# A change to a kernel

A Trainium2 kernel in Tile. Each change is traced through the code before it is run; then its result is given, and at the end why.

## The inputs

From the reference program:

~~~python
D_MODEL = 2048
BATCH = 1
SEQ = 256
DEPTH = 1
CHUNK = 64
CONV_W = 3
D_CONV = D_MODEL
N_HEADS = 16
N_KV_HEADS = 4
HEAD_DIM = 128
GROUP = N_HEADS // N_KV_HEADS
D_ATTN = N_HEADS * HEAD_DIM
D_KV = N_KV_HEADS * HEAD_DIM
IDX_HEADS = 16
IDX_DIM = 64
IDX_W_SCALE = (IDX_HEADS * IDX_DIM) ** -0.5
TOPK_MAX = 256
Q_BLOCK = 128
D_FF = 5632
ALPHA = (2.0 * DEPTH) ** 0.25
BETA = (8.0 * DEPTH) ** -0.25
LN_EPS = 1e-5
N_MOD = 6
_IN_SIZES = (D_CONV, D_CONV, D_CONV,
             D_ATTN, D_KV, D_KV,
             IDX_HEADS * IDX_DIM, IDX_DIM, IDX_HEADS,
             D_MODEL, D_MODEL)
D_IN = sum(_IN_SIZES)
kernel_name = "hybrid_shortconv_dsa_convffn_deepnorm_adaln"
_first_inputs = setup_inputs
_narrow_inputs = setup_inputs
~~~

The reference program's inputs, by name, type and shape:

~~~text
x: float32 [1, 256, 2048]
c: float32 [1, 2048]
w_cond: float32 [1, 2048, 12288]
b_cond: float32 [1, 12288]
w_in: float32 [1, 2048, 14416]
conv_a: float32 [1, 3, 2048]
idx_kn_g: float32 [1, 64]
idx_kn_b: float32 [1, 64]
w_a: float32 [1, 2048, 2048]
w_b: float32 [1, 2048, 2048]
w_o: float32 [1, 2048, 2048]
ln1_g: float32 [1, 2048]
ln1_b: float32 [1, 2048]
w_up: float32 [1, 2048, 11264]
conv_f: float32 [1, 3, 5632]
w_down: float32 [1, 5632, 2048]
ln2_g: float32 [1, 2048]
ln2_b: float32 [1, 2048]
~~~

## The kernel

This version passes the check below. Lines that stand in the diff are not repeated here, as marked.

~~~python
from contextlib import ExitStack
import numpy as np
import concourse.bass as bass
import concourse.tile as tile
from concourse import mybir
from concourse._compat import with_exitstack
from concourse.masks import make_identity
F32 = mybir.dt.float32
F32R = mybir.dt.float32r
AF = mybir.ActivationFunctionType
ALU = mybir.AluOpType
AX = mybir.AxisListType
P = 128
D = 2048
S = 256
KB = D // P
NT = S // P
G4 = 4
DFF = 5632
NFF = DFF // P
FF1 = 24
HEADS, KVH, HD = 16, 4, 128
IH, IDIM = 16, 64
TOPK = 64
CHUNK = 64
EPS = 1e-5
ALPHA = 2.0 ** 0.25
LOGIT_SCALE = HD ** -0.5
IDX_SCALE = (IH * IDIM) ** -0.5
# ... lines 30 to 37 stand in the diff
    PSUM = bass.MemoryType.PSUM
    const = ctx.enter_context(tc.tile_pool(name="const", bufs=1))
    wts = ctx.enter_context(tc.tile_pool(name="wts", bufs=1))
    acts = ctx.enter_context(tc.tile_pool(name="acts", bufs=1))
    tmp = ctx.enter_context(tc.tile_pool(name="tmp", bufs=1))
    psum = ctx.enter_context(tc.tile_pool(name="psum", bufs=1, space=PSUM))
    def row(ap, n0, n):
        return bass.AP(tensor=ap.tensor, offset=ap.offset + n0, ap=[[0, P], [1, n]])
    def act(name, dt=F32):
        return acts.tile([P, G4, S], dt, tag="act", bufs=25, name=name)
    def bank(name):
        return psum.tile([P, 512], F32, tag="mm", bufs=5, name=name)
    def abank(name):
        return psum.tile([P, 512], F32, tag="at", bufs=3, name=name)
    def raw(src, width=D):
        r = wts.tile([P, D], F32, tag="raw", bufs=4, name="raw")
        nc.sync.dma_start(r[:, :width], src)
        return r
    def unit(src, width=D):
        r = raw(src, width)
        hi = wts.tile([P, D], F32R, tag="hi", bufs=3, name="hi")
        nc.scalar.copy(hi[:, :width], r[:, :width])
        lo = wts.tile([P, D], F32R, tag="lo", bufs=3, name="lo")
        nc.vector.tensor_sub(lo[:, :width], r[:, :width], hi[:, :width].bitcast(F32))
        return hi, lo
    def split(hi, lo, x):
        nc.scalar.copy(hi, x)
        nc.vector.tensor_sub(lo, x, hi.bitcast(F32))
    class Split:
        def __init__(self, name, n=KB):
            self.name, self.hi, self.lo, self.n = name, [], [], n
        def parts(self, b):
            g, i = divmod(b, G4)
            if g == len(self.hi):
# ... lines 72 to 113 stand in the diff
    def cond(p, k):
        r = raw(t["w_cond"][p * KB + k])
        nc.vector.scalar_tensor_tensor(
            r, r, 1.0, c_b, op0=ALU.mult, op1=ALU.mult, accum_out=mod[:, p, k:k + 1])
        one = 0.0 if p in (0, 3) else 1.0
        nc.vector.tensor_scalar(
            mod[:, p, k:k + 1], mod[:, p, k:k + 1], bcond[:, p, k:k + 1], one,
            op0=ALU.add, op1=ALU.add)
    later = [(p, k) for p in (2, 3, 4, 5) for k in range(KB)]
    credit = [0.0]
    def background(rate):
        credit[0] += rate
        while credit[0] >= 1.0 and later:
# ... lines 127 to 231 stand in the diff
            per = 512 // nk
            lg = act("lg").rearrange("p a b -> p (a b)")[:, :4 * nk].rearrange("p (a b) -> p a b", a=4)
            for h0 in range(0, 4, per):
                ps = abank("lg")
                for i in range(per):
                    nc.tensor.matmul(
                        ps[:, i * nk:(i + 1) * nk], q[g][:, h0 + i, n * P:(n + 1) * P],
                        kT[:, g, :nk], start=True, stop=True)
                nc.vector.scalar_tensor_tensor(
                    lg[:, h0:h0 + per, :], ps.rearrange("p (a b) -> p a b", a=per), LOGIT_SCALE,
                    off[n][:, None, :].to_broadcast([P, per, nk]), op0=ALU.mult, op1=ALU.add)
            mx = tmp.tile([P, 4], F32, tag="mx", bufs=2, name="mx")
            nc.vector.tensor_reduce(mx, lg, axis=AX.X, op=ALU.max, negate=True)
            sm = tmp.tile([P, 4], F32, tag="sm", bufs=2, name="sm")
            for i in range(4):
                nc.scalar.activation(lg[:, i, :], lg[:, i, :], AF.Exp, bias=mx[:, i:i + 1],
                                     accum_out=sm[:, i:i + 1])
            nc.vector.reciprocal(sm, sm)
            for i in range(4):
                nc.vector.tensor_scalar_mul(lg[:, i, :], lg[:, i, :], sm[:, i:i + 1])
            po = abank("o")
            for k in range(n + 1):
                ps = abank("pT")
                for i in range(4):
                    nc.tensor.transpose(ps[:, i * P:(i + 1) * P], lg[:, i, k * P:(k + 1) * P], ident)
                pT = tmp.tile([P, 512], F32, tag="rl", bufs=3, name="pT")
                nc.scalar.copy(pT, ps)
# ... lines 259 to 362 stand in the diff
        nc.sync.dma_start(gr[:, 1, :], row(t["ln1_b"], c * 512, 512))
# ... lines 364 to 395 stand in the diff
                else:
# ... lines 397 to 410 stand in the diff
def _rows(w):
# ... lines 412 to 429 stand in the diff
        "w_b": _columns(a["w_b"][0]),
        "w_o": _rows(a["w_o"][0]),
        "ln1_cols": np.stack([a["ln1_g"][0], a["ln1_b"][0]]).reshape(2, KB, P).transpose(2, 0, 1),
        "ln1_g": a["ln1_g"][0],
        "ln1_b": a["ln1_b"][0],
        "w_up": _columns(a["w_up"][0]),
        "conv_f": a["conv_f"][0].reshape(3, NFF, P).transpose(2, 1, 0),
        "w_down": _rows(a["w_down"][0]),
        "ln2_g": a["ln2_g"][0],
        "ln2_b": a["ln2_b"][0],
    }
def build(shapes):
    import concourse.bacc as bacc
# ... lines 443 to 449 stand in the diff
    from concourse.bass_utils import run_bass_kernel_spmd
    arrays = {n: np.ascontiguousarray(v) for n, v in _layout({k: np.asarray(v) for k, v in inputs.items()}).items()}
    nc = build({n: v.shape for n, v in arrays.items()})
    r = run_bass_kernel_spmd(nc, [{f"in_{n}": v for n, v in arrays.items()}], core_ids=[0])
    return r.results[0]["out"].reshape(1, S, D)
~~~

## The check

Each version is built for the chip and then run in the instruction-level simulator with its race detector on. The run must end, and the outputs must be finite and agree with the reference within bounds. A version can fail by a data race, a semaphore race, a deadlock, NaN or inf, wrong values, a read of memory that it has not written, or a refusal by the build. The simulator fills memory that was never written with NaN and refuses most reads of bytes that still belong to an earlier tile. Tile gives a tile its slot at its first write; tiles of one tag take their slots in the order in which the code first writes them, while other ready work may be reordered; a deadlock over slots is found when the kernel is built. The race detector takes semaphore waits and drains, with what follows from them, as order. Queue order serves between TensorE's matmuls and transposes, except in the row-tile case below; on another engine it does not order a compute instruction's write after an earlier compute instruction's read, whatever the distance. It also counts as data races, when nothing orders them, two engines on one PSUM bank and 32-partition quadrant, reads included; two matmuls from different row tiles of one tiling mode into one bank and quadrant; and two Pool instructions in which different Q7 cores both read or both write the same 16 partitions, the cores being counted from each operand's start partition. A wait on an engine's compute instruction covers its earlier compute instructions. Most reads of SBUF or PSUM bytes last written under another tensor's name are refused, padding included.

## Change 1, to the kernel above

~~~diff
--- before.py
+++ after.py
@@ -30,8 +30,10 @@
 NEG = -3.0e38
 TAKEN = -3.3e38
 OFF = -1.0e37
+NSEG = 16
+SEGS = ((0, 2, 0, 8, 512), (2, 4, 0, 8, 512), (0, 4, 8, 16, 512), (4, 10, 0, 16, 256), (10, 16, 0, 16, 256))
 C_B, C_C, C_H, C_Q, C_K, C_V, C_QI, C_KI, C_GA, C_GB = (
-    0, 2048, 4096, 6144, 8192, 8704, 9216, 10240, 10240, 12288)
+    0, 2048, 4096, 6144, 8192, 8704, 9216, 10240, 10320, 12368)
 @with_exitstack
 def hybrid_block(ctx: ExitStack, tc: tile.TileContext, t, out):
     nc = tc.nc
@@ -72,42 +74,44 @@
                 self.hi.append(act(f"{self.name}h{g}", F32R))
                 self.lo.append(act(f"{self.name}l{g}", F32R))
             return self.hi[g][:, i, :], self.lo[g][:, i, :]
-    def wstat(ps, w, x, m=P):
-        hi, lo = w
+    def wstat(pss, ws, x, m=P):
         for k in range(KB):
             xh, xl = x.parts(k)
-            wh, wl = hi[:, k * m:(k + 1) * m], lo[:, k * m:(k + 1) * m]
-            nc.tensor.matmul(ps, wh, xh, start=k == 0, stop=False)
-            nc.tensor.matmul(ps, wh, xl, start=False, stop=False)
-            nc.tensor.matmul(ps, wl, xh, start=False, stop=k == KB - 1)
-    def xstat(ps, w, x, b0, first, last):
-        hi, lo = w
-        for i in range(G4):
-            xh, xl = x.parts(b0 + i)
-            wh, wl = hi[:, i * 512:(i + 1) * 512], lo[:, i * 512:(i + 1) * 512]
-            a, z = first and i == 0, last and i == G4 - 1
-            for n in range(NT):
-                s = slice(n * P, (n + 1) * P)
-                nc.tensor.matmul(ps[n], xh[:, s], wh, start=a, stop=False)
-                nc.tensor.matmul(ps[n], xh[:, s], wl, start=False, stop=False)
-                nc.tensor.matmul(ps[n], xl[:, s], wh, start=False, stop=z)
+            for ps, (hi, lo) in zip(pss, ws):
+                wh, wl = hi[:, k * m:(k + 1) * m], lo[:, k * m:(k + 1) * m]
+                nc.tensor.matmul(ps, wh, xh, start=k == 0, stop=False)
+                nc.tensor.matmul(ps, wh, xl, start=False, stop=False)
+                nc.tensor.matmul(ps, wl, xh, start=False, stop=k == KB - 1)
+    def xstat(ps, ws, x, b0, first, last):
+        for n in range(NT):
+            s = slice(n * P, (n + 1) * P)
+            for j, (hi, lo) in enumerate(ws):
+                for i in range(G4):
+                    xh, xl = x.parts(b0 + j * G4 + i)
+                    wh, wl = hi[:, i * 512:(i + 1) * 512], lo[:, i * 512:(i + 1) * 512]
+                    a = first and j == 0 and i == 0
+                    z = last and j == len(ws) - 1 and i == G4 - 1
+                    nc.tensor.matmul(ps[n], xh[:, s], wh, start=a, stop=False)
+                    nc.tensor.matmul(ps[n], xh[:, s], wl, start=False, stop=False)
+                    nc.tensor.matmul(ps[n], xl[:, s], wh, start=False, stop=z)
+    def groups(n, last):
+        return [(g, 1) for g in range(n)] if not last else [(g, 1) for g in range(n - 3)] + [(n - 3, 3)]
+    def row_of(cols, dst):
+        for g in range(4):
+            ps = abank("row")
+            for i in range(4):
+                k = 4 * g + i
+                nc.tensor.transpose(ps[:, i * P:(i + 1) * P], cols[:, k:k + 1].to_broadcast([P, P]), ident)
+            nc.scalar.copy(dst[g], ps)
+    c_col = const.tile([P, KB], F32)
+    nc.sync.dma_start(c_col, t["c"])
+    nc.scalar.activation(c_col, c_col, AF.Silu)
+    ident = const.tile([P, P], F32)
+    make_identity(nc, ident)
     c_b = tmp.tile([P, D], F32, tag="row", name="c_b")
-    nc.sync.dma_start(c_b, row(t["c"], 0, D))
-    nc.scalar.activation(c_b, c_b, AF.Silu)
+    row_of(c_col, [c_b[:, g * 512:(g + 1) * 512] for g in range(4)])
     bcond = const.tile([P, 6, KB], F32)
     nc.sync.dma_start(bcond, t["b_cond"])
-    ident = const.tile([P, P], F32)
-    make_identity(nc, ident)
-    conv_a = const.tile([P, KB, 3], F32)
-    nc.sync.dma_start(conv_a, t["conv_a"])
-    conv_f = const.tile([P, NFF, 3], F32)
-    nc.sync.dma_start(conv_f, t["conv_f"])
-    ln1 = const.tile([P, 2, KB], F32)
-    nc.sync.dma_start(ln1, t["ln1_cols"])
-    idx_gb = const.tile([P, 2, 2], F32)
-    nc.vector.memset(idx_gb, 0.0)
-    for j in range(2):
-        nc.sync.dma_start(idx_gb[64 * j:64 * j + 64, j, :], t["idx_gb"])
     mhalf = const.tile([P, 1], F32)
     nc.vector.memset(mhalf, -0.5)
     mod = const.tile([P, 6, KB], F32)
@@ -127,105 +131,185 @@
             credit[0] -= 1.0
             cond(*later.pop(0))
     u = Split("u")
-    for g in range(KB // G4):
-        xt = act(f"xt{g}")
-        nc.sync.dma_start(xt, t["x_t"][g])
-        for i in range(G4):
-            k = g * G4 + i
-            cond(0, k)
-            cond(1, k)
-            nc.vector.tensor_scalar(
-                xt[:, i, :], xt[:, i, :], mod[:, 1, k:k + 1], mod[:, 0, k:k + 1],
-                op0=ALU.mult, op1=ALU.add)
-            split(*u.parts(k), xt[:, i, :])
+    xt = {}
+    def modulated(k):
+        g, i = divmod(k, G4)
+        if i == 0:
+            xt[g] = act(f"xt{g}")
+            nc.sync.dma_start(xt[g], t["x_t"][g])
+        cond(0, k)
+        cond(1, k)
+        nc.vector.tensor_scalar(
+            xt[g][:, i, :], xt[g][:, i, :], mod[:, 1, k:k + 1], mod[:, 0, k:k + 1],
+            op0=ALU.mult, op1=ALU.add)
+        split(*u.parts(k), xt[g][:, i, :])
     def proj(c0, name):
         ps = bank(name)
-        wstat(ps[:, :S], unit(t["w_in"][c0]), u)
+        wstat([ps[:, :S]], [unit(t["w_in"][c0])], u)
         return ps
-    kw = tmp.tile([P, S], F32, tag="t1k", bufs=4, name="kw")
-    ps = bank("kw")
-    wstat(ps[:80, :S], unit(t["w_ki"], KB * 80), u, 80)
-    nc.scalar.copy(kw[:80], ps[:80, :S])
-    qi = [act(f"qi{g}") for g in range(2)]
-    for j in range(8):
-        ps = proj((C_QI) // P + j, "qi")
-        nc.scalar.copy(qi[j // 4][:, j % 4, :], ps[:, :S])
-    kT = act("kT")
-    for j in range(KVH):
-        ps = proj(C_K // P + j, "k")
-        nc.scalar.copy(kT[:, j, :], ps[:, :S])
-    q = []
-    for j in range(HEADS):
-        if j % G4 == 0:
-            q.append(act(f"q{j}"))
-        ps = proj(C_Q // P + j, "q")
-        nc.scalar.copy(q[-1][:, j % 4, :], ps[:, :S])
-        if j == 7:
-            vt = acts.tile([P, NT, 512], F32, tag="act", bufs=25, name="v")
-            pv = [bank("v0"), bank("v1")]
-            for g in range(4):
-                xstat(pv, unit(t["w_v"][g]), u, g * G4, g == 0, g == 3)
-            for n in range(NT):
-                nc.scalar.copy(vt[:, n, :], pv[n])
-    zz = tmp.tile([P, 2, P], F32, tag="t1k", bufs=4, name="zz")
-    nc.vector.memset(zz, 0.0)
-    kiT = tmp.tile([P, 2, S], F32, tag="kiT", name="kiT")
-    wi = tmp.tile([P, NT, IH], F32, tag="wi", name="wi")
+    qi, kT, q = [act(f"qi{g}") for g in range(2)], act("kT"), [act(f"q{g}") for g in range(4)]
+    vt = acts.tile([P, NT, 512], F32, tag="act", bufs=25, name="v")
+    cc, ch = [act(f"cc{g}") for g in range(4)], [act(f"ch{g}") for g in range(4)]
+    dst = qi + [kT, vt] + q + cc + ch
+    assert len(dst) == NSEG
+    def flat(x):
+        return x.rearrange("p a b -> p (a b)")
+    def seg_blocks(ps, w, k, i, n, c, first, last):
+        hi, lo = w
+        xh, xl = u.parts(k)
+        a = slice(i * n + c * P, i * n + (c + 1) * P)
+        nc.tensor.matmul(ps, hi[:, a], xh, start=first, stop=False, skip_group_check=True)
+        nc.tensor.matmul(ps, hi[:, a], xl, start=False, stop=False, skip_group_check=True)
+        nc.tensor.matmul(ps, lo[:, a], xh, start=False, stop=last, skip_group_check=True)
+    def seg_tokens(ps, w, k0, k1, n):
+        hi, lo = w
+        for m in range(NT):
+            s = slice(m * P, (m + 1) * P)
+            for k in range(k0, k1):
+                xh, xl = u.parts(k)
+                a = slice((k - k0) * n, (k - k0 + 1) * n)
+                nc.tensor.matmul(ps[m], xh[:, s], hi[:, a], start=k == k0, stop=False)
+                nc.tensor.matmul(ps[m], xh[:, s], lo[:, a], start=False, stop=False)
+                nc.tensor.matmul(ps[m], xl[:, s], hi[:, a], start=False, stop=k == k1 - 1)
+    done = [0]
+    def ahead(k):
+        while done[0] < k:
+            modulated(done[0])
+            done[0] += 1
+    def seg_unit(sg, j, w, ps):
+        k0, k1, u0, _, n = SEGS[sg]
+        if dst[u0 + j * n // 512] is vt:
+            f = [ps[0], ps[1]] if n == 512 else [ps[0][:, :256], ps[0][:, 256:]]
+            seg_tokens(f, w, k0, k1, n)
+            return
+        for c in range(n // P):
+            for k in range(k0, k1):
+                seg_blocks(ps[c // 2][:, c % 2 * S:(c % 2 + 1) * S], w, k, k - k0, n, c, k == k0, k == k1 - 1)
+    def seg_end(sg, j, ps):
+        k0, _, u0, _, n = SEGS[sg]
+        x = dst[u0 + j * n // 512]
+        for h, p in enumerate(ps):
+            if n == 256 and x is vt:
+                y, p = x[:, :, j % 2 * 256:(j % 2 + 1) * 256], p.rearrange("p (a b) -> p a b", a=2)
+            else:
+                b = h if n == 512 else j % 2
+                y = flat(x)[:, b * 512:(b + 1) * 512]
+            if k0 == 0:
+                nc.scalar.copy(y, p)
+            else:
+                nc.vector.tensor_add(y, y, p)
+    def segment(sg, to, each=None, lead=0):
+        k0, k1, u0, u1, n = SEGS[sg]
+        num = (u1 - u0) * 512 // n
+        start = max(done[0], k1)
+        if lead:
+            ws, pss = [], [[bank("s"), bank("s")] for _ in range(lead)]
+            for k in range(k0, k1):
+                ahead(k + 1)
+                if k < lead:
+                    ws.append(unit(t[f"w_s{sg}"][k], (k1 - k0) * n))
+                for j in range(lead):
+                    if j < len(ws):
+                        for kk in range(k0 if j == len(ws) - 1 else k, k + 1):
+                            for c in range(n // P):
+                                seg_blocks(pss[j][c // 2][:, c % 2 * S:(c % 2 + 1) * S], ws[j], kk, kk - k0, n, c,
+                                           kk == k0 and c % 2 == 0, kk == k1 - 1)
+        ahead(k1)
+        for j in range(num):
+            if j < lead:
+                ps = pss[j]
+            else:
+                w = unit(t[f"w_s{sg}"][j], (k1 - k0) * n)
+                ps = [bank("s") for _ in range(n // 256)]
+                seg_unit(sg, j, w, ps)
+            seg_end(sg, j, ps)
+            ahead(start + (to - start) * (j + 1) // num)
+            if each:
+                each(j)
+    segment(0, 4, lead=2)
+    segment(1, 6)
+    segment(2, 10)
+    conv_a = const.tile([P, KB, 3], F32)
+    nc.sync.dma_start(conv_a, t["conv_a"])
+    conv_f = const.tile([P, NFF, 3], F32)
+    nc.sync.dma_start(conv_f, t["conv_f"])
+    ln1 = const.tile([P, 2, KB], F32)
+    nc.sync.dma_start(ln1, t["ln1_cols"])
+    idx_gb = const.tile([P, 2, 2], F32)
+    nc.vector.memset(idx_gb, 0.0)
+    for j in range(2):
+        nc.sync.dma_start(idx_gb[64 * j:64 * j + 64, j, :], t["idx_gb"])
+    def conv3(dst, x, w):
+        nc.scalar.activation(dst, x[:, 0:S], AF.Copy, scale=w[:, 0:1])
+        for j in (1, 2):
+            nc.vector.scalar_tensor_tensor(
+                dst, x[:, j:j + S], w[:, j:j + 1], dst, op0=ALU.mult, op1=ALU.add)
+    def padded():
+        x = tmp.tile([P, S + 2], F32, tag="pad", bufs=2, name="pad")
+        nc.gpsimd.memset(x[:, 0:2], 0.0)
+        return x
+    def t1k(name):
+        return tmp.tile([P, S], F32, tag="t1k", bufs=4, name=name)
+    off = []
     def rstd(dst, var):
         nc.vector.tensor_scalar_add(dst, var, EPS)
         nc.gpsimd.tensor_tensor(dst, dst, mhalf, op=ALU.pow)
-    for n in range(NT):
-        s = slice(n * P, (n + 1) * P)
-        ps = abank("kwT")
-        nc.tensor.transpose(ps[:, :80], kw[:80, s], ident[:80, :80])
-        nc.scalar.activation(wi[:, n, :], ps[:, 64:80], AF.Copy, scale=IDX_SCALE)
-        st = tmp.tile([P, 6], F32, tag="st6", bufs=2, name="st")
-        mv = tmp.tile([P, 2], F32, tag="mv", bufs=2, name="mv")
-        rs = tmp.tile([P, 1], F32, tag="rs", bufs=2, name="rs")
-        nc.vector.bn_stats(st, ps[:, :64])
-        nc.vector.bn_aggr(mv, st)
-        rstd(rs, mv[:, 1:2])
-        for j in range(2):
-            nc.vector.tensor_scalar(
-                zz[:, j, 64 * j:64 * j + 64], ps[:, :64], mv[:, 0:1], rs,
-                op0=ALU.subtract, op1=ALU.mult)
-        pz = abank("kiT")
-        for j in range(2):
-            nc.tensor.transpose(pz[:, j * P:(j + 1) * P], zz[:, j, :], ident)
-            nc.vector.tensor_scalar(
-                kiT[:, j, s], pz[:, j * P:(j + 1) * P], idx_gb[:, j, 0:1], idx_gb[:, j, 1:2],
-                op0=ALU.mult, op1=ALU.add)
-    off = []
-    for n in range(NT):
-        nk = (n + 1) * P
-        per = 512 // nk
-        sc = tmp.tile([P, S], F32, tag="sc", bufs=2, name="sc")[:, :nk]
-        for h0 in range(0, IH, per):
-            ps = abank("dots")
-            for i in range(per):
-                h = h0 + i
-                nc.tensor.matmul(
-                    ps[:, i * nk:(i + 1) * nk], qi[h // 8][:, h // 2 % 4, n * P:(n + 1) * P],
-                    kiT[:, h % 2, :nk], start=True, stop=True)
-            rl = tmp.tile([P, 512], F32, tag="rl", bufs=3, name="rl")
-            nc.scalar.activation(rl, ps, AF.Relu)
-            for i in range(per):
-                h = h0 + i
-                r = rl[:, i * nk:(i + 1) * nk]
-                if h == 0:
-                    nc.vector.tensor_scalar_mul(sc, r, wi[:, n, 0:1])
-                else:
-                    nc.vector.scalar_tensor_tensor(
-                        sc, r, wi[:, n, h:h + 1], sc, op0=ALU.mult, op1=ALU.add)
-        nc.vector.memset(sc[:CHUNK, nk - CHUNK:], NEG)
-        m8 = tmp.tile([P, 8], F32, tag="m8", bufs=2, name="m8")
-        for _ in range(TOPK // 8):
-            nc.vector.max(m8, sc)
-            nc.vector.match_replace(sc, m8, sc, TAKEN)
-        nc.vector.tensor_scalar(sc, sc, TAKEN, OFF, op0=ALU.not_equal, op1=ALU.mult)
-        off.append(sc)
+    def indexer():
+        zz = tmp.tile([P, 2, P], F32, tag="t1k", bufs=4, name="zz")
+        nc.vector.memset(zz, 0.0)
+        kiT = tmp.tile([P, 2, S], F32, tag="kiT", name="kiT")
+        wi = tmp.tile([P, NT, IH], F32, tag="wi", name="wi")
+        for n in range(NT):
+            s = slice(n * P, (n + 1) * P)
+            ps = abank("kwT")
+            nc.tensor.transpose(ps[:, :80], kw[:80, s], ident[:80, :80])
+            nc.scalar.activation(wi[:, n, :], ps[:, 64:80], AF.Copy, scale=IDX_SCALE)
+            st = tmp.tile([P, 6], F32, tag="st6", bufs=2, name="st")
+            mv = tmp.tile([P, 2], F32, tag="mv", bufs=2, name="mv")
+            rs = tmp.tile([P, 1], F32, tag="rs", bufs=2, name="rs")
+            nc.vector.bn_stats(st, ps[:, :64])
+            nc.vector.bn_aggr(mv, st)
+            rstd(rs, mv[:, 1:2])
+            for j in range(2):
+                nc.vector.tensor_scalar(
+                    zz[:, j, 64 * j:64 * j + 64], ps[:, :64], mv[:, 0:1], rs,
+                    op0=ALU.subtract, op1=ALU.mult)
+            pz = abank("kiT")
+            for j in range(2):
+                nc.tensor.transpose(pz[:, j * P:(j + 1) * P], zz[:, j, :], ident)
+                nc.vector.tensor_scalar(
+                    kiT[:, j, s], pz[:, j * P:(j + 1) * P], idx_gb[:, j, 0:1], idx_gb[:, j, 1:2],
+                    op0=ALU.mult, op1=ALU.add)
+        for n in range(NT):
+            nk = (n + 1) * P
+            per = 512 // nk
+            sc = tmp.tile([P, S], F32, tag="sc", bufs=2, name="sc")[:, :nk]
+            for h0 in range(0, IH, per):
+                ps = abank("dots")
+                for i in range(per):
+                    h = h0 + i
+                    nc.tensor.matmul(
+                        ps[:, i * nk:(i + 1) * nk], qi[h // 8][:, h // 2 % 4, n * P:(n + 1) * P],
+                        kiT[:, h % 2, :nk], start=True, stop=True)
+                rl = tmp.tile([P, 512], F32, tag="rl", bufs=3, name="rl")
+                nc.scalar.activation(rl, ps, AF.Relu)
+                for i in range(per):
+                    h = h0 + i
+                    r = rl[:, i * nk:(i + 1) * nk]
+                    if h == 0:
+                        nc.vector.tensor_scalar_mul(sc, r, wi[:, n, 0:1])
+                    else:
+                        nc.vector.scalar_tensor_tensor(
+                            sc, r, wi[:, n, h:h + 1], sc, op0=ALU.mult, op1=ALU.add)
+            nc.vector.memset(sc[:CHUNK, nk - CHUNK:], NEG)
+            m8 = tmp.tile([P, 8], F32, tag="m8", bufs=2, name="m8")
+            for _ in range(TOPK // 8):
+                nc.vector.max(m8, sc)
+                nc.vector.match_replace(sc, m8, sc, TAKEN)
+            nc.vector.tensor_scalar(sc, sc, TAKEN, OFF, op0=ALU.not_equal, op1=ALU.mult)
+            off.append(sc)
     o = []
-    for g in range(KVH):
+    def attend(g):
         og = act(f"o{g}")
         for n in range(NT):
             nk = (n + 1) * P
@@ -259,104 +343,116 @@
                 nc.tensor.matmul(po, vt[:, k, g * P:(g + 1) * P], pT, start=k == 0, stop=k == n)
             nc.scalar.copy(og[:, :, n * P:(n + 1) * P], po.rearrange("p (a b) -> p a b", a=4))
         o.append(og)
-    def conv3(dst, x, w):
-        nc.scalar.activation(dst, x[:, 0:S], AF.Copy, scale=w[:, 0:1])
-        for j in (1, 2):
-            nc.vector.scalar_tensor_tensor(
-                dst, x[:, j:j + S], w[:, j:j + 1], dst, op0=ALU.mult, op1=ALU.add)
-    def padded():
-        x = tmp.tile([P, S + 2], F32, tag="pad", bufs=2, name="pad")
-        nc.gpsimd.memset(x[:, 0:2], 0.0)
-        return x
-    def t1k(name):
-        return tmp.tile([P, S], F32, tag="t1k", bufs=4, name=name)
+    segment(3, 16)
+    kw = tmp.tile([P, S], F32, tag="t1k", bufs=4, name="kw")
+    ps = bank("kw")
+    wstat([ps[:80, :S]], [unit(t["w_ki"], KB * 80)], u, 80)
+    nc.scalar.copy(kw[:80], ps[:80, :S])
+    def meanwhile(j):
+        background(0.25)
+        if j == 7:
+            indexer()
+        if j in (11, 13, 15, 17):
+            attend((j - 11) // 2)
+        if j >= 24:
+            for b in (2 * (j - 24), 2 * (j - 24) + 1):
+                x = padded()
+                y = cc[b // 4][:, b % 4, :]
+                nc.vector.tensor_mul(x[:, 2:], y, ch[b // 4][:, b % 4, :])
+                conv3(y, x, conv_a[:, b, :])
+    segment(4, 16, meanwhile)
     ya = Split("ya")
     for j in range(KB):
-        pc = proj(C_C // P + j, "cc")
-        cc = t1k("cc")
-        nc.scalar.copy(cc, pc[:, :S])
-        ph = proj(C_H // P + j, "ch")
-        x = padded()
-        nc.vector.tensor_mul(x[:, 2:], cc, ph[:, :S])
-        y = t1k("y")
-        conv3(y, x, conv_a[:, j, :])
-        pb = proj(C_B // P + j, "cb")
+        y = cc[j // 4][:, j % 4, :]
+        pb = proj(j, "cb")
         nc.vector.tensor_mul(y, y, pb[:, :S])
         split(*ya.parts(j), y)
-        background(1.1)
+        background(0.75)
     ma = [act(f"ma{g}") for g in range(KB // G4)]
     for j in range(KB):
-        pg = proj(C_GA // P + j, "ga")
+        pg = proj(KB + j, "ga")
         sg = t1k("sg")
         nc.scalar.activation(sg, pg[:, :S], AF.Sigmoid)
+        background(0.42)
         pa = bank("a")
-        wstat(pa[:, :S], unit(t["w_a"][j]), ya)
+        wstat([pa[:, :S]], [unit(t["w_a"][j])], ya)
         nc.vector.tensor_mul(ma[j // 4][:, j % 4, :], sg, pa[:, :S])
-        background(1.1)
+        background(0.42)
     yb = Split("yb")
     for k in range(KB):
         split(*yb.parts(k), o[k // 4][:, k % 4, :])
     mg = Split("mg")
     for j in range(KB):
-        pg = proj(C_GB // P + j, "gb")
+        pg = proj(2 * KB + j, "gb")
         sg = t1k("sg")
         nc.scalar.activation(sg, pg[:, :S], AF.Sigmoid)
+        background(0.42)
         pb = bank("b")
-        wstat(pb[:, :S], unit(t["w_b"][j]), yb)
+        wstat([pb[:, :S]], [unit(t["w_b"][j])], yb)
         m = t1k("m")
         nc.vector.tensor_mul(m, sg, pb[:, :S])
         nc.vector.tensor_add(m, m, ma[j // 4][:, j % 4, :])
         split(*mg.parts(j), m)
-        background(2.0)
-    def row_of(p):
-        r = tmp.tile([P, D], F32, tag="row", name=f"row{p}")
-        for g in range(4):
-            ps = abank("row")
-            for i in range(4):
-                k = 4 * g + i
-                nc.tensor.transpose(ps[:, i * P:(i + 1) * P],
-                                    mod[:, p, k:k + 1].to_broadcast([P, P]), ident)
-            nc.scalar.copy(r[:, g * 512:(g + 1) * 512], ps)
-        return r
-    gm = row_of(2)
+        background(0.42)
+    gm = [flat(x)[:, h * 512:(h + 1) * 512] for x in (act("gm"), act("gm")) for h in range(2)]
+    row_of(mod[:, 2, :], gm)
     v = []
+    ab = const.tile([P, 2, KB], F32)
+    nc.vector.tensor_mul(ab[:, 0, :], ln1[:, 0, :], mod[:, 4, :])
+    nc.vector.tensor_mul(ab[:, 1, :], ln1[:, 1, :], mod[:, 4, :])
+    nc.vector.tensor_add(ab[:, 1, :], ab[:, 1, :], mod[:, 3, :])
+    u2 = Split("u2")
     st = tmp.tile([P, NT, 4, 6], F32, tag="stats", bufs=1, name="st1")
+    def moments(st, n):
+        mv = tmp.tile([P, 2], F32, tag="mv", bufs=2, name="mv")
+        rs = tmp.tile([P, 1], F32, tag="rs", bufs=2, name="rs")
+        nc.vector.bn_aggr(mv, st[:, n].rearrange("p a b -> p (a b)"))
+        rstd(rs, mv[:, 1:2])
+        return mv[:, 0:1], rs
+    def modulated2(n):
+        s = slice(n * P, (n + 1) * P)
+        mean, rs = moments(st, n)
+        off = tmp.tile([P, 1], F32, tag="nmr", bufs=2, name="nmr")
+        nc.vector.scalar_tensor_tensor(off, mean, -1.0, rs, op0=ALU.mult, op1=ALU.mult)
+        for g in range(KB // G4):
+            y = v[g][:, n, :]
+            nc.scalar.activation(y, y, AF.Identity, scale=rs, bias=off)
+            ps = abank("zT")
+            x = tmp.tile([P, G4, P], F32, tag="rl", bufs=3, name="u2")
+            for i in range(G4):
+                nc.tensor.transpose(ps[:, i * P:(i + 1) * P], y[:, i * P:(i + 1) * P], ident)
+            for i in range(G4):
+                k = g * G4 + i
+                if i < 3:
+                    nc.vector.tensor_scalar(
+                        x[:, i, :], ps[:, i * P:(i + 1) * P], ab[:, 0, k:k + 1], ab[:, 1, k:k + 1],
+                        op0=ALU.mult, op1=ALU.add)
+                else:
+                    nc.scalar.activation(x[:, i, :], ps[:, i * P:(i + 1) * P], AF.Identity,
+                                         scale=ab[:, 0, k:k + 1], bias=ab[:, 1, k:k + 1])
+            u2.parts(g * G4)
+            hi, lo = u2.hi[g][:, :, s], u2.lo[g][:, :, s]
+            nc.scalar.copy(hi, x)
+            eng = nc.gpsimd if n == 0 else nc.vector
+            last = eng.tensor_sub(lo, x, hi.bitcast(F32))
+        return last
     for c in range(4):
         vc = acts.tile([P, NT, 512], F32, tag="act", bufs=25, name=f"v{c}")
         xr = acts.tile([P, NT, 512], F32, tag="act", bufs=25, name=f"xr{c}")
         nc.sync.dma_start(xr, t["x"][:, :, c * 512:(c + 1) * 512])
         pm = [bank("m0"), bank("m1")]
-        for g in range(4):
-            xstat(pm, unit(t["w_o"][c * 4 + g]), mg, g * G4, g == 0, g == 3)
+        for g, m in groups(4, c == 3):
+            xstat(pm, [unit(t["w_o"][c * 4 + g + i]) for i in range(m)], mg, g * G4, g == 0, g + m == 4)
+            if c < 3:
+                background(0.6)
+        v.append(vc)
         for n in range(NT):
-            nc.vector.tensor_mul(vc[:, n, :], gm[:, c * 512:(c + 1) * 512], pm[n])
-            nc.vector.scalar_tensor_tensor(
-                vc[:, n, :], xr[:, n, :], ALPHA, vc[:, n, :], op0=ALU.mult, op1=ALU.add)
-            nc.vector.bn_stats(st[:, n, c, :], vc[:, n, :])
-        v.append(vc)
-    def norm(st, v, n):
-        mv = tmp.tile([P, 2], F32, tag="mv", bufs=2, name="mv")
-        rs = tmp.tile([P, 1], F32, tag="rs", bufs=2, name="rs")
-        nc.vector.bn_aggr(mv, st[:, n].rearrange("p a b -> p (a b)"))
-        rstd(rs, mv[:, 1:2])
-        for c in range(4):
-            nc.vector.tensor_scalar(v[c][:, n, :], v[c][:, n, :], mv[:, 0:1], rs,
-                                    op0=ALU.subtract, op1=ALU.mult)
-    for n in range(NT):
-        norm(st, v, n)
-    ab = const.tile([P, 2, KB], F32)
-    nc.vector.tensor_mul(ab[:, 0, :], ln1[:, 0, :], mod[:, 4, :])
-    nc.vector.tensor_mul(ab[:, 1, :], ln1[:, 1, :], mod[:, 4, :])
-    nc.vector.tensor_add(ab[:, 1, :], ab[:, 1, :], mod[:, 3, :])
-    u2 = Split("u2")
-    for k in range(KB):
-        ps = abank("zT")
-        for n in range(NT):
-            nc.tensor.transpose(ps[:, n * P:(n + 1) * P], v[k // 4][:, n, (k % 4) * P:(k % 4 + 1) * P], ident)
-        x = t1k("u2")
-        nc.vector.tensor_scalar(x, ps[:, :S], ab[:, 0, k:k + 1], ab[:, 1, k:k + 1],
-                                op0=ALU.mult, op1=ALU.add)
-        split(*u2.parts(k), x)
+            y = vc[:, n, :]
+            nc.vector.tensor_mul(y, gm[c], pm[n])
+            nc.vector.scalar_tensor_tensor(y, xr[:, n, :], ALPHA, y, op0=ALU.mult, op1=ALU.add)
+            nc.vector.bn_stats(st[:, n, c, :], y)
+            if c == 3:
+                last = modulated2(n)
     for c in range(4):
         gr = acts.tile([P, 2, 512], F32, tag="act", bufs=25, name="lnrow")
         nc.sync.dma_start(gr[:, 0, :], row(t["ln1_g"], c * 512, 512))
@@ -364,32 +460,46 @@
         for n in range(NT):
             nc.gpsimd.tensor_mul(v[c][:, n, :], v[c][:, n, :], gr[:, 0, :])
             nc.gpsimd.tensor_add(v[c][:, n, :], v[c][:, n, :], gr[:, 1, :])
-    gf = row_of(5)
     st2 = tmp.tile([P, NT, 4, 6], F32, tag="stats", bufs=1, name="st2")
     for half, (f0, f1) in enumerate(((0, FF1), (FF1, NFF))):
         h = Split(f"h{half}", f1 - f0)
         for f in range(f0, f1):
-            pa = bank("ha")
-            wstat(pa[:, :S], unit(t["w_up"][f]), u2)
+            pa, pg = bank("ha"), bank("hg")
+            if f == 0:
+                wstat([pa[:, :S], pg[:, :S]], [unit(t["w_up"][f]), unit(t["w_up"][NFF + f])], u2)
+            else:
+                wstat([pa[:, :S]], [unit(t["w_up"][f])], u2)
             x = padded()
             nc.scalar.copy(x[:, 2:], pa[:, :S])
             y = t1k("hy")
             conv3(y, x, conv_f[:, f, :])
             nc.scalar.activation(y, y, AF.Gelu_apprx_tanh)
-            pg = bank("hg")
-            wstat(pg[:, :S], unit(t["w_up"][NFF + f]), u2)
+            if f > 0:
+                wstat([pg[:, :S]], [unit(t["w_up"][NFF + f])], u2)
             nc.vector.tensor_mul(y, y, pg[:, :S])
             split(*h.parts(f - f0), y)
+            with tc.issue_after(last.ins):
+                background(0.75)
+        if half == 0:
+            assert not later
+            gf = tmp.tile([P, D], F32, tag="row", name="gf")
+            gf = [gf[:, g * 512:(g + 1) * 512] for g in range(4)]
+            row_of(mod[:, 5, :], gf)
+        if half == 1:
+            ln2 = []
+            for c in range(4):
+                ln2.append(acts.tile([P, 2, 512], F32, tag="act", bufs=25, name="ln2"))
+                nc.sync.dma_start(ln2[c][:, 0, :], row(t["ln2_g"], c * 512, 512))
+                nc.sync.dma_start(ln2[c][:, 1, :], row(t["ln2_b"], c * 512, 512))
         ng = (f1 - f0) // G4
         for c in range(4):
-            cs = slice(c * 512, (c + 1) * 512)
             pm = [bank("y0"), bank("y1")]
-            for g in range(ng):
-                xstat(pm, unit(t["w_down"][c * (NFF // G4) + f0 // G4 + g]), h, g * G4,
-                      g == 0, g == ng - 1)
+            for g, m in groups(ng, half == 1 and c == 3):
+                ws = [unit(t["w_down"][c * (NFF // G4) + f0 // G4 + g + i]) for i in range(m)]
+                xstat(pm, ws, h, g * G4, g == 0, g + m == ng)
             for n in range(NT):
                 y = tmp.tile([P, 512], F32, tag="rl", bufs=3, name="yd")
-                nc.vector.tensor_mul(y, gf[:, cs], pm[n])
+                nc.vector.tensor_mul(y, gf[c], pm[n])
                 if half == 0:
                     nc.vector.scalar_tensor_tensor(
                         v[c][:, n, :], v[c][:, n, :], ALPHA, y, op0=ALU.mult, op1=ALU.add)
@@ -397,14 +507,12 @@
                     nc.vector.tensor_add(v[c][:, n, :], v[c][:, n, :], y)
                     nc.vector.bn_stats(st2[:, n, c, :], v[c][:, n, :])
     for n in range(NT):
-        norm(st2, v, n)
+        mean, rs = moments(st2, n)
         for c in range(4):
-            gr = acts.tile([P, 2, 512], F32, tag="act", bufs=25, name="lnrow2")
-            nc.sync.dma_start(gr[:, 0, :], row(t["ln2_g"], c * 512, 512))
-            nc.sync.dma_start(gr[:, 1, :], row(t["ln2_b"], c * 512, 512))
-            nc.vector.tensor_mul(v[c][:, n, :], v[c][:, n, :], gr[:, 0, :])
-            nc.vector.tensor_add(v[c][:, n, :], v[c][:, n, :], gr[:, 1, :])
-            nc.sync.dma_start(out[n * P:(n + 1) * P, c * 512:(c + 1) * 512], v[c][:, n, :])
+            y = v[c][:, n, :]
+            nc.vector.scalar_tensor_tensor(y, y, mean, ln2[c][:, 0, :], op0=ALU.subtract, op1=ALU.mult)
+            nc.vector.scalar_tensor_tensor(y, y, rs, ln2[c][:, 1, :], op0=ALU.mult, op1=ALU.add)
+            nc.sync.dma_start(out[n * P:(n + 1) * P, c * 512:(c + 1) * 512], y)
 def _columns(w):
     k, n = w.shape
     return np.ascontiguousarray(w.reshape(k // P, P, n // P, P).transpose(2, 1, 0, 3)).reshape(n // P, P, k)
@@ -412,18 +520,23 @@
     k, n = w.shape
     w = w.reshape(k // 512, 4, P, n // 512, 512).transpose(3, 0, 2, 1, 4)
     return np.ascontiguousarray(w).reshape(n // 512 * (k // 512), P, 2048)
+def _segment(w, k0, k1, u0, u1, n):
+    w = w[k0 * P:k1 * P, u0 * 512:u1 * 512].reshape(k1 - k0, P, -1, n).transpose(2, 1, 0, 3)
+    return np.ascontiguousarray(w).reshape(w.shape[0], P, (k1 - k0) * n)
 def _layout(a):
     x, w_in = a["x"][0], a["w_in"][0]
-    blocks = np.concatenate([w_in[:, :C_KI], w_in[:, C_KI + 80:]], 1)
+    whole = np.concatenate([w_in[:, :C_C], w_in[:, C_GA:]], 1)
+    seg = np.concatenate([w_in[:, a:b] for a, b in (
+        (C_QI, C_KI), (C_K, C_V), (C_V, C_QI), (C_Q, C_K), (C_C, C_Q))], 1)
     return {
         "x": x.reshape(NT, P, D).transpose(1, 0, 2),
         "x_t": x.T.reshape(KB // G4, G4, P, S).transpose(0, 2, 1, 3),
-        "c": a["c"].reshape(D),
+        "c": a["c"].reshape(KB, P).T,
         "w_cond": a["w_cond"][0].T.reshape(6 * KB, P, D),
         "b_cond": a["b_cond"][0].reshape(6, KB, P).transpose(2, 0, 1),
-        "w_in": _columns(blocks),
+        "w_in": _columns(whole),
         "w_ki": w_in[:, C_KI:C_KI + 80].reshape(KB, P, 80).transpose(1, 0, 2).reshape(P, KB * 80),
-        "w_v": _rows(w_in[:, C_V:C_QI]),
+        **{f"w_s{i}": _segment(seg, *g) for i, g in enumerate(SEGS)},
         "conv_a": a["conv_a"][0].reshape(3, KB, P).transpose(2, 1, 0),
         "idx_gb": np.stack([a["idx_kn_g"][0], a["idx_kn_b"][0]], 1),
         "w_a": _columns(a["w_a"][0]),
@@ -443,7 +556,7 @@
     nc = bacc.Bacc("TRN2", target_bir_lowering=False, num_devices=1)
     t = {n: nc.dram_tensor(f"in_{n}", list(s), F32, kind="ExternalInput").ap() for n, s in shapes.items()}
     out = nc.dram_tensor("out", [S, D], F32, kind="ExternalOutput").ap()
-    with tile.TileContext(nc) as tc:
+    with tile.TileContext(nc, schedule_with_timeline_sim=True) as tc:
         hybrid_block(tc, t, out)
     return nc
 def kernel(**inputs):
~~~

### Trace

1. Hunks in order.
- Constants: `SEGS`, `NSEG`; `C_GA`, `C_GB` become 10320, 12368.
- `wstat` and `xstat` take lists; `groups`, `c_col` are new; `row_of` moves up and takes `cols, dst`; `c_b` (tag "row") is filled through TensorE; the constant loads move later.
- `modulated`, the `seg_*` functions and `segment` replace per-block projections. Sixteen "act" tiles are partial sums in SBUF; banks carry the name "s".
- `indexer` and `attend` become functions called from `meanwhile`; conv runs in place in `cc`.
- `background` rates change in every loop; `gm` moves to two "act" tiles; `ab` is computed before the `w_o` loop; `modulated2` is new.
- FFN: first pair fused, `issue_after`, `gf` built after half 0's `w_up` loop, `ln2` rows preloaded, final norm rewritten.
- `_segment`, `_layout`, and a timeline-sim flag for scheduling.

2. Does the column map hold? The sizes sum 3*2048 + 2048 + 512 + 512 + 1024 + 64 + 16 = 10320, so the gates start at 10320. `whole` is B, GA, GB, read as `proj(j)`, `proj(KB + j)`, `proj(2 * KB + j)`. `seg` is 1024 + 512 + 512 + 2048 + 4096 = 8192 = 16*512 columns, in the order of `dst`: qi, kT, vt, q, cc, ch. `_segment` gives (unit, P, k, n) and the reader slices `i * n + c * P`. These agree. Widths are 1024, 1024, 2048, 1536, 1536, all within `D`.

3. Does the lead path lose a partial sum through cleared bits? For `segment(0, 4, lead=2)`, k=0: `ws` has one entry, so j=0 runs kk=0. Block c=0 has start true and c=1 start false in the same bank. The Trainium skill's PSUM page says the first clears the whole bank's bits over the written quadrants, so c=1 finds its bits clear and overwrites. At k=1, j=0 runs kk=1 and accumulates; j=1 runs kk=0 and 1. In `seg_unit`, c is outer and k inner, so c=1's start comes when c=0 is complete, and its data stay. Four "mm" banks of five are held. The vt half-banks follow the same sequential pattern. Sound.

4. Do the "act" slots suffice? After segment 2 there are 16 `dst` tiles plus u groups 0 to 2 (6 tiles) and xt2: 23. At k=12 xt3 makes 24, h3 25, and l3 needs xt2's slot, whose last read is at k=11. After segment 3 there are 24. `indexer` at j=7 frees the two qi tiles: 22. `attend(0)` adds lg, og, lg: 25, then q[0] and both lg go. Later attends repeat that. No cycle here.

5. Are the sums complete when read? In segment 4, unit j is `dst[j // 2]`: qi at 0-3, kT 4-5, vt 6-7, q[0] 8-9, q[3] 14-15. `indexer` runs after j=7, `attend(0)` after 11, `attend(3)` after 17. For j=24, blocks 0 and 1 of ch were just added by `seg_end`; at j=31 blocks 30 - 16 = 14 and 15. `kw` is written before `segment(4, ...)`. All producers precede their readers.

6. `row_of(c_col, ...)`: `c_col` is DMA-written and passed through Silu, `ident` is made before, and the transpose of a broadcast column gives c along the free dim on every partition. `c_b` is then what `cond` reads. Closed by `nc.scalar.copy(dst[g], ps)`.

7. Are the columns of `mod` written when `ab` reads them? `later` lists p = 2, 3, 4, 5 with 16 columns each: entries 0-15 are p=2, 16-31 p=3, 32-47 p=4. Each entry costs one credit: `while credit[0] >= 1.0 and later:`, `credit[0] -= 1.0`, `cond(*later.pop(0))`. Credits before `ab`:
- segment 4 has (16 - 0)*512//256 = 32 units, each `background(0.25)`: 8.00.
- the ya loop, 16 * 0.75 = 12.00, total 20.00.
- the ma loop, 16 * (0.42 + 0.42) = 13.44, total 33.44.
- the mg loop, 13.44, total 46.88.

So 46 entries have been popped: all of p=2, all of p=3, and p=4 for k = 0 to 13. The gm read, `row_of(mod[:, 2, :], gm)`, is covered, and `mod[:, 3, :]` is covered. But `nc.vector.tensor_mul(ab[:, 0, :], ln1[:, 0, :], mod[:, 4, :])` reads all 16 columns, and columns 14 and 15 have no writer yet.

8. Could something else have filled them? `mod = const.tile([P, 6, KB], F32)` is the last line of its hunk, at old line 113, directly before `def cond`; no memset follows. `modulated` calls only `cond(0, k)` and `cond(1, k)`. The next credits are `background(0.6)` inside the `w_o` loop: 47.48 after one group, 48.08 after two, traced after `ab`. Tile follows traced order for dependencies, so those conds are writes after the read, and it cannot put them before it. The unwritten read is therefore the same on every schedule. Rounding does not matter: 46.88 is far from 48. The old code took 1.1 + 1.1 + 2.0 per block, 67.2 credits, and so had all 64 entries before `ab`.

9. What follows from it? The const pool has one slot per tag and nothing earlier held these bytes, so the simulator's NaN fill is what is read. It reaches `ab` columns 14 and 15, then `u2`, then every FFN column.

10. Remaining places. `assert not later`: 46.88 + 7.2 = 54.08, and 24 * 0.75 = 18 more exceeds 64, so it holds at the end of half 0's `w_up` loop, and `gf` reads a complete `mod[:, 5, :]`. `gf` reuses "row" after the last cond has read `c_b`. In `modulated2` the Pool `tensor_sub` uses SBUF operands only, which is legal. The local `off` there does not shadow the list used by `attend`. The final norm is (y - mean)*g, then *rs + b, correct algebra. `groups(4, True)` gives (0,1), (1,3): three hi/lo pairs, matching `bufs=3`; raw has 4.

11. Weighing: the one certain fault is the read of `mod[:, 4, 14:16]` before any write, caused by the lowered background rates with `ab` ahead of the `w_o` loop. It should be met at the first `ab` multiply, before any output. It may be reported as NaN, since the fill is NaN, but the root and first event is the read of never-written memory. Forecast: the version fails by that read.

Verdict before the run: it reads memory that it has not written, or goes out of bounds (chance of passing: 4 in 100).

### Result

The version read memory that it had not written, or went out of bounds.

~~~text
RuntimeError: Attempt to read data for sbuf tensor mod_107 (id: 11) accessed memory that's partially uninitialized
~~~

## Trying a fix

Step 7 found this fault: the message's `mod_107` is the tile `mod`, partially uninitialized in `mod[:, 4, 14:16]` at the first `ab` multiply. The `ab` arithmetic must follow 48 credits and precede `modulated2`; the `c == 3` pass allows both and keeps the lowered rates.

~~~diff
--- before.py
+++ after.py
@@ -399,7 +399,4 @@
     v = []
     ab = const.tile([P, 2, KB], F32)
-    nc.vector.tensor_mul(ab[:, 0, :], ln1[:, 0, :], mod[:, 4, :])
-    nc.vector.tensor_mul(ab[:, 1, :], ln1[:, 1, :], mod[:, 4, :])
-    nc.vector.tensor_add(ab[:, 1, :], ab[:, 1, :], mod[:, 3, :])
     u2 = Split("u2")
     st = tmp.tile([P, NT, 4, 6], F32, tag="stats", bufs=1, name="st1")
@@ -447,4 +444,8 @@
                 background(0.6)
         v.append(vc)
+        if c == 3:
+            nc.vector.tensor_mul(ab[:, 0, :], ln1[:, 0, :], mod[:, 4, :])
+            nc.vector.tensor_mul(ab[:, 1, :], ln1[:, 1, :], mod[:, 4, :])
+            nc.vector.tensor_add(ab[:, 1, :], ab[:, 1, :], mod[:, 3, :])
         for n in range(NT):
             y = vc[:, n, :]
~~~

Twelve calls of `background(0.6)` precede the `c == 3` pass, so credits reach 46.88 + 7.2 = 54.08 and all 48 entries through p=4 are traced before `ab` reads them. `modulated2` is called later in the same pass. No tile is added, so space is unchanged. The moved order could disturb the schedule, and a slot fault at the build or a race after the old stopping point could still show, but neither is evident. Chance of passing: 87 in 100.

The patched version passed the check.

The run confirms that forming `ab` in the `c == 3` pass removes the unwritten read, and that no second fault was hidden behind it; the patched version was not run on a chip. It is a cure: 54 entries are traced before the read, and the lowered rates stay. What it gives up is forming `ab` ahead of the `w_o` loop. Keeping the old place by `background` calls alone would have needed at least 1.12 more credits ahead of it, since 46.88 must reach 48; one added `background(1.2)` there would give 48.08. That variant was not run.

## Why change 1 failed

The deciding rule is Tile's: dependencies follow traced order, so a write traced after a read cannot serve it. Before the change, the multiplies stood behind the `w_o` loop and 16 × 4.2 = 67.2 credits, enough for all 64 entries of `later`. A chip would be harmed: by the code, it would take leftover bytes as modulation scale (not run).

The trace in hindsight. Steps 7 and 8 decided it, and both hold: the count of credits, and the exclusion of any other writer before `ab`. The spread of NaN in step 9 was not run, since the read itself was refused, which settles step 11's doubt between NaN and an uninitialized read. The failing run left the bank argument of step 3 untested for values; the pass of the patched version, whose lines there are the same, bears it out. No deciding step rested on left-out lines; step 8 used the hunk that ends with `mod = const.tile([P, 6, KB], F32)`.

To carry over. When a change lowers the rates of a credit-driven background queue, or moves a consumer earlier, sum the credits traced before each consumer and compare the whole number with the place in the queue, counted from 1, of the last entry it reads.
